# A change to a kernel

A Trainium2 kernel in raw Bass. Each change is traced through the code before it is run; then its result is given, and at the end why.

## The inputs

From the reference program:

~~~python
D_MODEL = 1024
BATCH = 1
SEQ = 256
DEPTH = 2
CHUNK = 64
N_MIXERS = 2
N_A = (DEPTH + 1) // 2
N_B = DEPTH // 2
NORM_EPS = 1e-6
MLA_HEADS = 8
QK_NOPE = 128
QK_ROPE = 64
QK_HEAD = QK_NOPE + QK_ROPE
V_HEAD = 128
Q_LORA = 384
KV_LORA = 256
ROPE_BASE = 10000.0
Q_BLOCK = 128
LRU_WIDTH = D_MODEL
LRU_HEADS = 8
LRU_BLOCK = LRU_WIDTH // LRU_HEADS
CONV_WIDTH = 4
LRU_C = 8.0
DENSE_FF = 2816
N_EXPERTS = 8
TOP_K = 2
EXPERT_FF = 3584
MAX_POS_OFFSET = 8192
kernel_name = "hybrid_mla_rglru_moe_stream_encoder"
~~~

The reference program's inputs, by name, type and shape:

~~~text
x: float32 [1, 256, 1024]
positions: int32 [1, 256]
norm_mix: float32 [2, 1024]
norm_ffn: float32 [2, 1024]
mla_w_in: float32 [1, 1024, 704]
mla_g_qa: float32 [1, 384]
mla_w_qb: float32 [1, 384, 1536]
mla_g_kva: float32 [1, 256]
mla_w_kvb: float32 [1, 256, 2048]
mla_g_qn: float32 [1, 192]
mla_g_kn: float32 [1, 192]
mla_w_o: float32 [1, 1024, 1024]
lru_w_in: float32 [1, 1024, 2048]
lru_b_in: float32 [1, 2048]
lru_conv_w: float32 [1, 4, 1024]
lru_conv_b: float32 [1, 1024]
lru_w_gate_a: float32 [1, 8, 128, 128]
lru_b_gate_a: float32 [1, 8, 128]
lru_w_gate_i: float32 [1, 8, 128, 128]
lru_b_gate_i: float32 [1, 8, 128]
lru_lambda: float32 [1, 1024]
lru_w_out: float32 [1, 1024, 1024]
lru_b_out: float32 [1, 1024]
ffn_w1: float32 [1, 1024, 2816]
ffn_w3: float32 [1, 1024, 2816]
ffn_w2: float32 [1, 2816, 1024]
moe_w_router: float32 [1, 1024, 8]
moe_b_router: float32 [1, 8]
moe_w1: float32 [1, 8, 1024, 3584]
moe_w3: float32 [1, 8, 1024, 3584]
moe_w2: float32 [1, 8, 3584, 1024]
~~~

## The kernel

This version passes the check below. Parts that the changes do not touch are left out, as marked.

~~~python
from contextlib import ExitStack
import numpy as np
import concourse.bass as bass
from concourse import mybir
ALU = mybir.AluOpType
ACT = mybir.ActivationFunctionType
AX = mybir.AxisListType
F32 = mybir.dt.float32
F32R = mybir.dt.float32r
I32 = mybir.dt.int32
U32 = mybir.dt.uint32
P = 128
BANK = 512
SBUF_BASE, SBUF_END = 16512, 229344
NORM_EPS = 1e-6
ROPE_BASE = 10000.0
UNIT = 2048
RAW_SLOTS = 14
ATT_SLOTS = 5
HI_SLOTS = 6
AHEAD = 5
MOE_AHEAD = 3
GROUP = 2
NEG = -1.0e30
MISS = 1000.0
# ... lines 26 to 31 left out
class Region:
    def __init__(self, nc, base, size):
        self.nc, self.base, self.at, self.end = nc, base, base, base + size
    def take(self, name, shape, dtype=F32):
        size = 4 * int(np.prod(shape[1:]))
        tensor = self.nc.alloc_sbuf_tensor_at(name, shape, dtype, offset=self.at)
        self.at += (size + 31) // 32 * 32
        assert self.at <= self.end, (name, self.at, self.end)
        return tensor
    def skip(self, size):
        part = Region(self.nc, self.at, size)
# ... lines 43 to 45 left out
class Chain:
    def __init__(self, engine, sem):
        self.engine, self.sem, self.count = engine, sem, 0
    def step(self, instruction):
        instruction.then_inc(self.sem, 1)
        self.count += 1
    def settle(self):
        self.engine.wait_ge(self.sem, self.count)
    def link(self, instruction):
        self.step(instruction)
        self.settle()
def encoder_trunk(nc, x, positions, norm_mix, norm_ffn, mla_w_in, mla_g_qa, mla_w_qb, mla_g_kva,
# ... lines 58 to 61 left out
    _, SEQ, D = x.shape
    TT = SEQ // P
    KD = D // P
# ... lines 65 to 68 left out
    NOPE = mla_w_kvb.shape[2] // HEADS - V_HEAD
# ... lines 70 to 75 left out
    LRU_HEADS, E = lru_w_gate_a.shape[1], moe_w1.shape[1]
# ... lines 77 to 102 left out
    LSTEPS = LRU_HEADS // 2
# ... lines 104 to 107 left out
    U_O = [add((0, rows_of(lru_w_out[0], 2 * s, 2))) for s in range(LSTEPS)]
# ... lines 109 to 131 left out
    N_BODY = len(body_units)
# ... lines 133 to 155 left out
    res = sbuf.take("residual", [P, TT, D])
    act_both = sbuf.take("act_both", [P, 2, KD * SEQ], F32R)
    act_hi, act_lo = act_both[:, 0, :], act_both[:, 1, :]
    mid = sbuf.skip(18432)
    raw_region = sbuf.skip(RAW_SLOTS * UNIT * 4)
    hi_region = sbuf.skip(HI_SLOTS * UNIT * 4)
# ... lines 162 to 167 left out
    ident = sbuf.take("ident", [P, P])
# ... lines 169 to 171 left out
    ones = sbuf.take("ones", [P, P])
    before = sbuf.take("before", [P, P])
    slot_ids = sbuf.take("slot_ids", [P, 2 * P])
    expert_ids = sbuf.take("expert_ids", [P, E])
    w_router = sbuf.take("w_router", [P, KD, E])
    b_router = sbuf.take("b_router", [P, E])
    sumsq = sbuf.take("sumsq", [P, 8])
    rstd = sbuf.take("rstd", [P, 8])
    minus_half = sbuf.take("minus_half", [P, 16])
    rank = sbuf.take("rank", [P, TT, E])
    gates = sbuf.take("gates", [P, TT, E, 2])
# ... lines 183 to 189 left out
    def over(base, size):
        return Region(nc, base, size)
# ... lines 192 to 211 left out
    homes = [m.at] + [raw_region.base + slot_of(N_PRE - RAW_SLOTS + s) * UNIT * 4 for s in range(KEPT)]
    xc, ra, iu, tm, ly_hi, ly_lo = [], [], [], [], [], []
    for s, home in enumerate(homes):
        m = over(home, UNIT * 4)
        for bufs, name in ((xc, "xb_conv"), (ra, "r_then_a"), (iu, "i_then_y"), (tm, "t_then_mult")):
            bufs.append(m.take(f"{name}{s}", [P, 2, SEQ]))
        ly_hi.append(over(home + 2048, 2048).take(f"lru_y_hi{s}", [P, 2, SEQ], F32R))
        ly_lo.append(over(home + 6144, 2048).take(f"lru_y_lo{s}", [P, 2, SEQ], F32R))
    a_squared = gate = xc
# ... lines 221 to 227 stand in the diff
    hT_hi = m.take("expert_hT_hi", [P, CHUNK], F32R)
    hT_lo = m.take("expert_hT_lo", [P, CHUNK], F32R)
    m = over(hi_region.base + MOE_AHEAD * UNIT * 4, (HI_SLOTS - MOE_AHEAD) * UNIT * 4)
    in_hi = m.take("expert_in_hi", [P, KD, GROUP * P], F32R)
# ... lines 232 to 237 stand in the diff
    hcat = far.take("hcat", [P, TT, CAT])
    lat_at = far.at
    lat_hi = far.take("latent_hi", [P, LAT, SEQ], F32R)
# ... lines 241 to 244 left out
    act_squares = over(far.at, 5120).take("act_key_squares", [P, KV_LORA + HEADS * NOPE])
    qT = far.take("qT_nope", [P, HEADS, SEQ])
    qrT = far.take("qT_rope", [P, HEADS, SEQ])
    squares = over(far.at, 5632).take("key_squares", [P, KV_LORA + 2 * ROPE + HEADS * NOPE])
# ... lines 249 to 282 left out
    with ctx:
        ps = ctx.enter_context(nc.psum_tensor("ps", [P, 8, BANK], F32))
        def sem(name):
            return ctx.enter_context(nc.semaphore(name))
# ... lines 287 to 289 left out
        unit_used = sem("unit_used")
# ... lines 291 to 297 left out
        sq_act, sq_dve = sem("sq_act"), sem("sq_dve")
        rstd_ready = sem("rstd_ready")
# ... lines 300 to 303 left out
        res_ready = sem("res_ready")
# ... lines 305 to 327 left out
        y_ready, y_hi_ready, y_lo_ready = sem("y_ready"), sem("y_hi_ready"), sem("y_lo_ready")
        lam_exp, lam_ready = sem("lam_exp"), sem("lam_ready")
        w_gained = sem("w_gained")
# ... lines 331 to 336 stand in the diff
        sel_ready, gathered, slots_picked = sem("sel_ready"), sem("gathered"), sem("slots_picked")
        in_hi_ready, in_lo_ready = sem("in_hi_ready"), sem("in_lo_ready")
        gate_col_ready, token_ready = sem("gate_col_ready"), sem("token_ready")
# ... lines 340 to 345 left out
        dve_own, pool_own, out_sem = sem("dve_own"), sem("pool_own"), sem("out_sem")
        R_PRE = 3 * 2 * TT
        block = ctx.enter_context(nc.Block())
        def experts(engine, body, prologue=None, last=None, extra=None):
# ... lines 350 to 365 left out
        def column(e):
            return slice(e, e + 1) if isinstance(e, int) else bass.ds(e, 1)
# ... lines 368 to 379 left out
        TURN_BANK = dict(zip(TURN_ORDER, (0, 1, 2, 3, 0, 1, 2, 3, 0, 4, 5, 1, 6, 7)))
# ... lines 381 to 384 left out
        def _(sp):
            sp.dma_start(rows[0:R_FFN, :], vectors[0][1]).then_inc(mix_landed, 16)
            for c in range(2):
                for i in range(TT):
                    at = slice(c * BANK, (c + 1) * BANK)
                    sp.dma_start(res[:, i, at], x[0, i * P:(i + 1) * P, at]).then_inc((x_landed, x2_landed)[c], 16)
            for g, parts in enumerate(units):
                if g <= N_ATT:
                    users = [u for u in range(g) if slot_of(u) == slot_of(g)]
                    if users:
                        sp.wait_ge(unit_used, users[-1] + 1)
# ... lines 396 to 403 left out
                else:
                    sp.wait_ge(unit_used, g - RAW_SLOTS + 1)
                for c0, src in parts:
                    n, w = src.shape[1], src.shape[2]
                    dst = raw[slot_of(g)][:, c0:c0 + n * w].rearrange("p (k n) -> p k n", k=n)
                    sp.dma_start(dst, src).then_inc(raw_landed[slot_of(g)], 16)
            def one_pass(base, d, e):
                one = slice(e, e + 1) if isinstance(e, int) else bass.ds(e, 1)
                w1, w3, w2 = (w[0, one] for w in (moe_w1, moe_w3, moe_w2))
                for u, (name, k0, n, c0, w) in enumerate(body_units):
                    src = {"w1": w1, "w3": w3, "w2": w2}[name][:, k0 * P:(k0 + n) * P, c0:c0 + w]
                    slot = slot_of(N_PRE + u)
                    dst = raw[slot][:, :].rearrange("p (k n) -> p k n", k=n)
                    if isinstance(base, int) and base + d * N_BODY + u < RAW_SLOTS:
                        sp.wait_ge(unit_used, min(N_PRE + u - RAW_SLOTS + KEPT + 1, N_PRE))
                    else:
                        sp.wait_ge(unit_used, base + (d * N_BODY + N_PRE + u - RAW_SLOTS + 1))
                    sp.dma_start(dst, src.rearrange("o (k p) n -> p (o k) n", p=P)).then_inc(raw_landed[slot], 16)
            def body(n, e, off):
                base = held(sp, n * N_BODY)
# ... lines 424 to 430 left out
        def _(pool):
            own = Chain(pool, pool_own)
            def power(dst, src, n, scale, bias, done):
                own.link(pool.tensor_scalar(dst, src, scale, bias, ALU.mult, ALU.add))
                pool.tensor_tensor(dst, dst, minus_half[:, 0:n], ALU.pow).then_inc(done, 1)
            def norm(i):
                pool.wait_ge(sq_act, i + 1)
                pool.wait_ge(sq_dve, i + 1)
# ... lines 439 to 441 left out
            pool.affine_select(out=ident[:], in_=ident[:], compare_op=ALU.not_equal, fill=1.0,
                               base=0, pattern=[[-1, P]], channel_multiplier=1).then_inc(const_ready, 1)
            for r, src in vectors[1:]:
                pool.dma_start(rows[r:r + src.shape[0], :], src).then_inc(vec_landed, 16)
# ... lines 446 to 450 left out
            pool.dma_start(w_router[:], moe_w_router[0].rearrange("(k p) e -> p k e", p=P)).then_inc(small_landed, 16)
# ... lines 452 to 459 left out
            own.step(pool.affine_select(out=before[:], in_=before[:], compare_op=ALU.is_gt, fill=0.0,
                                        base=0, pattern=[[1, P]], channel_multiplier=-1))
# ... lines 462 to 470 left out
            pool.memset(sumsq[:, 7:8], 0.0).then_inc(const_ready, 1)
# ... lines 472 to 474 left out
            pool.tensor_tensor(rstd[:, 2:6], rstd[:, 2:6], minus_half[:, 0:4], ALU.pow).then_inc(lat_rstd, 1)
            for half in range(2):
                pool.wait_ge(k_meaned, half + 1)
                at = rsh[:, 0, :].rearrange("p (i h) -> p i h", h=HEADS)[:, :, 4 * half:4 * half + 4]
                ms = ssh[:, 0, :].rearrange("p (i h) -> p i h", h=HEADS)[:, :, 4 * half:4 * half + 4]
                pool.tensor_tensor(at, ms, minus_half[:, 0:8].rearrange("p (i h) -> p i h", i=TT),
                                   ALU.pow).then_inc(head_rstd, 1)
            for j in range(PAIRS):
                pool.wait_ge(head_sq_act, HEADS + 2 * (j + 1))
                pool.wait_ge(head_sq, TT + 2 * (j + 1))
                at = rsh[:, 1, :].rearrange("p (i h) -> p i h", h=HEADS)[:, :, 2 * j:2 * j + 2]
                ms = ssh[:, 1, :].rearrange("p (i h) -> p i h", h=HEADS)[:, :, 2 * j:2 * j + 2]
# ... lines 487 to 494 stand in the diff
            pool.wait_ge(rows_stored, 16 * TT)
            pool.wait_ge(res_ready, R_PRE)
            for i in range(TT):
                pool.dma_start(out[0, i * P:(i + 1) * P, :], res[:, i, :]).then_inc(out_sem, 16)
# ... lines 499 to 546 left out
        def _(pe):
# ... lines 548 to 568 left out
            pe.transpose(ps[:, 0, 0:R_FFN], rows[0:R_FFN, :], ident[0:R_FFN, 0:R_FFN]).then_inc(rows_turned, 1)
            warm(6)
            def turn_norm(i):
                src = xn if i else res
# ... lines 573 to 585 left out
            def turn_latents(*chunks):
                for c in chunks:
                    bank, half = lat_place(c)
# ... lines 589 to 641 left out
            def turn(kind, p):
                bank = TURN_BANK[kind, p]
                for kk in range(1 if kind == "QR" else 2):
                    for i in range(TT):
                        if kind == "K":
                            src = kn[:, i, 2 * p + kk, :]
                        elif kind == "Q":
                            src = qn[:, i, 2 * p + kk, 0:NOPE]
                        else:
                            t, q = (kr, 2 * p + kk) if kind == "R" else (qr, p)
                            src = t[:, i, 2 * q:2 * q + 2, :].rearrange("p h d -> p (h d)")
# ... lines 653 to 709 left out
            def turn_probs(h):
# ... lines 711 to 715 left out
                for j in range(3):
                    ins = pe.transpose(ps[:, 4 + h % 2, j * P:(j + 1) * P], pr[h % 4][:, j * P:(j + 1) * P],
                                       ident[:])
                ins.then_inc(probs_turned, 1)
            def values(h):
# ... lines 721 to 724 left out
                    pe.wait_ge(kqT_dve, 6)
                    pe.wait_ge(kqT_act, 8)
                pe.matmul(ps[:, 6 + h % 2, 0:SEQ], vt[:, 0, h, :], prT[h % 2][:, 0:SEQ],
# ... lines 728 to 738 stand in the diff
                            ins.then_inc(unit_used if (i, c) == (TT - 1, 1) else sum_ready, 1)
                    return
                for kk in range(2):
                    for i in range(TT):
                        a = chunk_parts(kk, i)
                        for c in range(2):
                            ins = product(ps[:, 2 * i + c, :], a, cols_of(g, kk * D + c * BANK, BANK),
                                          first and kk == 0, False)
                ins.then_inc(unit_used, 1)
# ... lines 748 to 769 left out
            def ffn_up(g, s, which):
                use(g)
                for c in range(2):
                    bank = 4 + 2 * which + c
                    for k in range(KD):
# ... lines 775 to 777 left out
                        def whole():
                            return pe.matmul(ps[:, bank, :].rearrange("p (j t) -> p j t", j=2), w[0],
                                             act_both[:, :, k * SEQ:(k + 1) * SEQ], start=k == 0, stop=k == KD - 1)
# ... lines 781 to 785 left out
                ins.then_inc(unit_used, 1)
            def ffn_down(s):
                pe.wait_ge(f_lo_ready, s + 1)
                if s == 0:
                    pe.wait_ge(res_ready, 4)
# ... lines 791 to 807 left out
            def lru_in(g, bank, counted=True):
                use(g)
                for c in range(2):
                    for k in range(KD):
                        if g == U_X[0] and c == 0:
                            pe.wait_ge(act_lo_ready, 2 * KD + k + 1)
                        ins = product(ps[:, bank, c * SEQ:(c + 1) * SEQ],
# ... lines 815 to 824 stand in the diff
                pe.wait_ge(sig_ready, 4 * s)
                pe.wait_ge(xc_lo_ready, s + 1)
                for a in range(2):
# ... lines 828 to 832 left out
            def bias_rows():
                pe.wait_ge(res_ready, 8)
# ... lines 835 to 858 left out
            lru_gates(3, unit_used, 2)
# ... lines 860 to 864 left out
            bias_rows()
            lru_out(0)
            lru_out(1)
# ... lines 868 to 906 stand in the diff
                col = d * P
                first = n + d if isinstance(n, int) else None
                def split(u):
                    pe.wait_ge(lo_ready, u_base + (u0 + u + 1))
                def turn(t):
                    pe.wait_ge(h_ready, t_base + (t0 + t + 1))
                    if t == 0:
                        if first is None:
                            pe.wait_ge(token_ready, held(pe, n + 1))
                        else:
                            pe.wait_ge(token_ready, min(first + 2, E))
# ... lines 918 to 921 left out
                def pick_slots(e, c, number):
                    pe.wait_ge(sel_ready, held(pe, number * TT))
# ... lines 924 to 934 left out
                def up(table, t, first_bank):
                    c0, w = MCOLS[t]
                    for j in range(UPS[t]):
                        u = table[t, j]
                        split(u)
                        if t == 0 and table is M_W1:
                            if first is not None and first < GROUP:
# ... lines 942 to 945 left out
                        name, k0, nk, _, _ = body_units[u]
                        for k in range(nk):
                            kk = k0 + k
                            a = (in_hi[:, kk, col:col + P], in_lo[:, kk, col:col + P])
                            for b in range(w // BANK):
                                ins = product(ps[:, first_bank + b, :], a, cols_of(N_PRE + u, k * w + b * BANK, BANK),
                                              kk == 0, kk == KD - 1)
# ... lines 953 to 958 stand in the diff
                                pick_slots(first + 1, (first + 1) % GROUP, first + 2)
                        for turned in range(MSTEPS - 1):
                            if u == TURN_AT[turned]:
                                turn(turned)
                def down(t):
                    if t == 0 and not (isinstance(n, int) and n + d == 0):
                        pe.wait_ge(out_ready, h_base + h0)
                    for j in range(DOWNS[t]):
# ... lines 967 to 969 left out
                        last = kind == "last" and u == N_BODY - 1
# ... lines 971 to 977 left out
                        ins.then_inc(unit_used, 1)
# ... lines 979 to 1003 left out
        def _(act):
            split = [0]
            def hi(g):
# ... lines 1007 to 1009 left out
                if g >= HI_SLOTS:
                    act.wait_ge(unit_used, g - HI_SLOTS + 1)
                act.activation(w_hi[hi_slot(g)][:, 0:width[g]], raw[slot_of(g)][:, 0:width[g]],
                               ACT.Copy).then_inc(hi_ready, 1)
            def hi_piece(g, q):
                if q == 0:
# ... lines 1016 to 1018 left out
                    act.wait_ge(unit_used, g - HI_SLOTS + 1)
# ... lines 1020 to 1023 left out
            def norm_squares(i):
                if i == 0:
                    act.wait_ge(x_landed, 16 * TT)
                    act.wait_ge(x2_landed, 16 * TT)
                else:
                    act.wait_ge(res_ready, 4 * i - 2)
                act.activation(xn[:, 0, :], res[:, 0, :], ACT.Square, accum_out=sumsq[:, 0:1]).then_inc(sq_act, 1)
            def norm_apply(i):
                act.wait_ge(rstd_ready, i + 1)
                act.activation(xn[:, 0, :], res[:, 0, :], ACT.Copy, scale=rstd[:, 0:1]).then_inc(xn0_ready, 1)
            def norm_hi_block(i, gain, k):
                act.wait_ge(xn_turned, 4 * i + k // 2 + 1)
                act.activation(act_hi[:, k * SEQ:(k + 1) * SEQ], ps[:, 4 + k // 2, k % 2 * SEQ:(k % 2 + 1) * SEQ],
                               ACT.Copy, scale=cols[:, gain + k:gain + k + 1]).then_inc(act_hi_ready, 1)
# ... lines 1038 to 1062 left out
            def latent_hi(c, turned):
                act.wait_ge(lat_turned, turned)
                bank, half = lat_place(c)
# ... lines 1066 to 1074 left out
            act.activation(act_junk[:, 0:Q_LORA], hcat[:, 0, 0:Q_LORA], ACT.Square,
                           accum_out=sumsq[:, 2:3]).then_inc(cat_sq, 1)
            act.activation(act_squares[:, 0:KV_LORA], hcat[:, 0, Q_LORA:Q_LORA + KV_LORA], ACT.Square,
                           accum_out=sumsq[:, 4:5]).then_inc(cat_sq, 1)
# ... lines 1079 to 1083 left out
            def copy_keys(j):
                act.wait_ge(unit_used, U_KV[j] + 1)
                for c in range(2):
                    src = ps[:, 4 * j + c, :].rearrange("p (h d) -> p h d", h=2)
# ... lines 1088 to 1090 left out
            def copy_values(j):
                for c in range(2):
                    src = ps[:, 4 * j + c, :].rearrange("p (h d) -> p h d", h=2)
# ... lines 1094 to 1096 left out
            def key_squares(j):
                act.wait_ge(kv0_copied, 4 * j + 2)
                for h in range(4 * j, 4 * j + 4):
                    act.activation(act_squares[:, KV_LORA + h * NOPE:KV_LORA + (h + 1) * NOPE], kn[:, 0, h, :], ACT.Square,
                                   accum_out=ssh[:, 0, h:h + 1]).then_inc(head_sq_act, 1)
# ... lines 1102 to 1112 left out
            def query_squares(j):
                act.wait_ge(q_copied, 2 * j + 2)
                act.wait_ge(head_sq_act, HEADS + 2 * j)
                for h in range(2 * j, 2 * j + 2):
                    act.activation(act_junk[:, h % 2 * QK_HEAD:(h % 2 + 1) * QK_HEAD], qn[:, 0, h, :], ACT.Square,
                                   accum_out=ssh[:, 1, h:h + 1]).then_inc(head_sq_act, 1)
            def turned_copy(kind, p):
                act.wait_ge(kq_turned, TURN_ORDER.index((kind, p)) + 1)
                src = ps[:, TURN_BANK[kind, p], :].rearrange("p (a t) -> p a t", a=2)
# ... lines 1122 to 1156 left out
            def exps(h):
# ... lines 1158 to 1160 left out
                for i in range(TT):
                    at = slice(i * P, i * P + (i + 1) * P)
                    act.activation(pr[h % 4][:, at], ps[:, (h + 2) % 4, at], ACT.Exp, bias=smax[:, h, i:i + 1],
                                   scale=rsh[:, 1, i * HEADS + h:i * HEADS + h + 1],
                                   accum_out=ssum[:, h, i:i + 1]).then_inc(exp_ready, 1)
# ... lines 1166 to 1215 left out
            def x_work(s):
                act.wait_ge(unit_used, U_X[s] + 1)
# ... lines 1218 to 1223 left out
            def conv_hi(s):
                act.wait_ge(conv_ready, 2 * (s + 1))
                act.activation(lc_hi[:], xc[s][:], ACT.Copy).then_inc(xc_hi_ready, 1)
            def sigmoids(s):
                if s < LSTEPS - 1:
                    act.wait_ge(gates_done, s + 1)
                else:
                    act.wait_ge(unit_used, U_G[0] + 1)
# ... lines 1232 to 1247 left out
            def gelu(s):
                act.wait_ge(unit_used, U_G[s] + 1)
# ... lines 1250 to 1253 left out
            def out_hi(s):
                act.wait_ge(y_ready, s + 1)
                act.activation(ly_hi[s][:], iu[s][:], ACT.Copy).then_inc(y_hi_ready, 1)
# ... lines 1257 to 1276 left out
            hi(U_O[1])
            for s in range(LSTEPS):
# ... lines 1279 to 1282 left out
            hi(U_O[2])
            out_hi(0)
            out_hi(1)
            gelu(3)
            out_hi(2)
            hi(U_O[3])
# ... lines 1289 to 1307 stand in the diff
                    act.activation(in_hi[:, 4 * b:4 * (b + 1), c * P:(c + 1) * P],
                                   ps[:, 2 + b, :].rearrange("p (k t) -> p k t", k=4), ACT.Copy).then_inc(in_hi_ready, 1)
            def take_in():
                per = BANK // (GROUP * P)
                for b in range(IN_BANKS):
                    act.wait_ge(gathered, b + 1)
                    act.activation(in_hi[:, per * b:per * (b + 1), :], ps[:, b, :].rearrange("p (k t) -> p k t", k=per),
                                   ACT.Copy).then_inc(in_hi_ready, 1)
            def one_pass(bases, d, l_base, kind):
                u_base, t_base, v_base, h_base, n = bases
                u0, t0, v0, h0 = d * N_BODY + N_PRE, d * MSTEPS, d * TURNS, d * 2
                first = n + d if isinstance(n, int) else None
                def hi_of(u):
# ... lines 1321 to 1323 left out
                    act.wait_ge(unit_used, u_base + (u0 + u - MOE_AHEAD + 1))
                    act.activation(w_hi[hi_slot(N_PRE + u)][:], raw[slot][:], ACT.Copy).then_inc(hi_ready, 1)
                def silu(t):
                    w = MCOLS[t][1]
                    act.wait_ge(unit_used, u_base + (u0 + M_W1[t, UPS[t] - 1] + 1))
                    act.activation(e_h[:, 0:w], ps[:, 0:w // BANK, :].rearrange("p b n -> p (b n)"),
                                   ACT.Silu).then_inc(silu_ready, 1)
                def turned(t):
                    for b in range(MCOLS[t][1] // BANK):
                        act.wait_ge(h_turned, v_base + (v0 + 2 * t + b + 1))
                        act.activation(hT_hi[:, b * BANK:(b + 1) * BANK], ps[:, 6 + b, :], ACT.Copy).then_inc(hT_hi_ready, 1)
# ... lines 1335 to 1353 left out
                if kind != "last":
                    act.wait_ge(unit_used, u_base + (u0 + N_BODY))
# ... lines 1356 to 1358 left out
                for b in range(2):
                    if kind == "last":
                        act.wait_ge(*((half_summed, 1), (unit_used, u_base + (u0 + N_BODY)))[b])
# ... lines 1362 to 1376 left out
        def _(dve):
# ... lines 1378 to 1395 left out
            def norm_scale(i):
                if i == 0:
                    dve.wait_ge(x_landed, 16 * TT)
                    dve.wait_ge(x2_landed, 16 * TT)
                else:
                    dve.wait_ge(res_ready, 4 * i)
                dve.tensor_tensor_reduce(xn[:, 1, :], res[:, 1, :], res[:, 1, :], 1.0, 0.0, ALU.mult, ALU.add,
                                         sumsq[:, 1:2]).then_inc(sq_dve, 1)
# ... lines 1404 to 1458 left out
            def latent_lo(n):
                c = LAT_ORDER[n]
                bank, half = lat_place(c)
# ... lines 1462 to 1510 left out
            def copy_keys(j):
                dve.wait_ge(unit_used, U_KV[j] + 1)
                for c in range(2):
                    src = ps[:, 4 * j + 2 + c, :].rearrange("p (h d) -> p h d", h=2)
# ... lines 1515 to 1517 left out
            def copy_values(j):
                for c in range(2):
                    src = ps[:, 4 * j + 2 + c, :].rearrange("p (h d) -> p h d", h=2)
# ... lines 1521 to 1561 left out
            def turned_copy(kind, p):
                dve.wait_ge(kq_turned, TURN_ORDER.index((kind, p)) + 1)
                src = ps[:, TURN_BANK[kind, p], :].rearrange("p (a t) -> p a t", a=2)
# ... lines 1565 to 1629 left out
            def add_residual(last_unit, n):
                for i in range(TT):
                    for c in range(2):
                        if (i, c) == (TT - 1, 1):
                            dve.wait_ge(unit_used, last_unit + 1)
# ... lines 1635 to 1637 left out
                        dve.tensor_tensor(res[:, i, at], res[:, i, at], ps[:, 2 * i + c, :], ALU.add).then_inc(res_ready, 1)
# ... lines 1639 to 1649 left out
            def sum_a(s):
                dve.wait_ge(unit_used, U_F1[s] + 1)
                fold(f_h[s % 2], 4).then_inc(f_a_summed, 1)
            def f_mult(s):
                h = f_h[s % 2][:]
                dve.wait_ge(unit_used, U_F3[s] + 1)
# ... lines 1656 to 1686 left out
            own.step(dve.tensor_scalar(decay[:, 0, :], d[:], -8.0, None, ALU.mult))
# ... lines 1688 to 1694 left out
                    lo(U_F1[s] + AHEAD + 2)
            add_residual(U_F2[FSTEPS - 1], 1)
            norm_scale(2)
# ... lines 1698 to 1703 stand in the diff
                for c in range(2):
                    h = 2 * s + c
                    def tap(j):
                        return cols[:, R_CW + j * KD + h:R_CW + j * KD + h + 1]
                    own.step(dve.tensor_scalar(xc[s][:, c, :], xpad[:, c, 0:SEQ], tap(0), cols[:, R_CB + h:R_CB + h + 1],
                                               ALU.mult, ALU.add))
                own.settle()
                for j in range(1, 4):
                    for c in range(2):
# ... lines 1713 to 1716 left out
                        ins.then_inc(conv_ready, 1) if j == 3 else own.step(ins)
# ... lines 1718 to 1771 left out
            lo(U_O[2])
            out_lo(1)
            gate_out(3)
            out_lo(2)
            lo(U_O[3])
            out_lo(3)
# ... lines 1778 to 1801 stand in the diff
                own.step(dve.max(top[:, i, :], logits[:, i, :]))
            own.settle()
            for i in range(TT):
                own.step(dve.max_index(ridx[:, i, :], top[:, i, :], logits[:, i, :]))
            dve.tensor_tensor(diff[:, :, 0:1], top[:, :, 1:2], top[:, :, 0:1], ALU.subtract).then_inc(top_ready, 1)
            own.settle()
            own.link(dve.tensor_copy(idx_f[:], ridx[:]))
# ... lines 1809 to 1828 stand in the diff
                for i in range(TT):
                    dve.tensor_scalar(sel[:, i, c * P:(c + 1) * P], slot_ids[:, off:off + P], rank[:, i, column(e)], None,
                                      ALU.is_equal).then_inc(sel_ready, 1)
# ... lines 1832 to 1846 left out
            def take_in():
                per = BANK // (GROUP * P)
                for b in range(IN_BANKS):
                    dve.wait_ge(in_hi_ready, b + 1)
                    at = slice(per * b, per * (b + 1))
                    dve.tensor_tensor(in_lo[:, at, :], ps[:, b, :].rearrange("p (k t) -> p k t", k=per),
                                      in_hi[:, at, :].bitcast(F32), ALU.subtract).then_inc(in_lo_ready, 1)
            def one_pass(bases, d, e, off, kind):
                u_base, t_base, v_base, h_base, n = bases
                u0, t0, v0, h0 = d * N_BODY + N_PRE, d * MSTEPS, d * TURNS, d * 2
                first = n + d if isinstance(n, int) else None
# ... lines 1858 to 1862 left out
                def mult(t):
                    w = MCOLS[t][1]
                    dve.wait_ge(unit_used, u_base + (u0 + M_W3[t, UPS[t] - 1] + 1))
# ... lines 1866 to 1882 left out
                for u in range(MOE_AHEAD, N_BODY):
# ... lines 1884 to 1887 left out
                    if done == M_W3[0, UPS[0] - 1]:
# ... lines 1889 to 1891 left out
                        elif first is not None and first + 1 < E:
                            take_slots(first + 2, (first + 1) % GROUP, first)
# ... lines 1894 to 1899 left out
                if first is not None and GROUP <= first + 1 < E:
                    take_rows(2 * (first + 1), (first + 1) % GROUP)
                if kind in ("mid", "next"):
                    for u in range(MOE_AHEAD - 1):
                        lo_of(N_BODY + u)
# ... lines 1905 to 1914 stand in the diff
                own.settle()
                dve.tensor_copy(top_experts[:], key_at[:]).then_inc(keys_sorted, 1)
            def group(n, e, off, kind):
# ... lines 1918 to 1920 left out
            experts(dve, lambda n, e, off: group(n, e, off, "next"), first_tokens,
                    lambda n, e, off: group(n, e, off, "last"),
# ... lines 1923 to 1943 left out
~~~

## The check

Each version is built for the chip and then run in the instruction-level simulator with its race detector on. The run must end, and the outputs must be finite and agree with the reference within bounds. A version can fail by a data race, a semaphore race, a deadlock, NaN or inf, wrong values, a read of memory that it has not written, or a refusal by the build. The simulator fills memory that was never written with NaN and refuses most reads of bytes that still belong to an earlier tile.

## Change 1, to the kernel above

~~~diff
--- before.py
+++ after.py
@@ -221,7 +221,8 @@
     m = over(mid.base, 18432)
     rx = m.take("router_x", [P, TT, D])
     rxT = m.take("router_xT", [P, KD, SEQ])
-    rsm = [m.take(f"router_small{i}", [P, TT, 8]) for i in range(10)]
+    rsm = [m.take(f"router_small{i}", [P, TT + (i == 6), 8]) for i in range(10)]
+    logits_T = m.take("logits_T", [P, SEQ])
     ridx = m.take("router_idx", [P, TT, 8], U32)
     m = over(mid.base, 18432)
     e_h = m.take("expert_h", [P, CHUNK])
@@ -232,6 +233,7 @@
     in_lo = m.take("expert_in_lo", [P, KD, GROUP * P], F32R)
     sel = m.take("select", [P, TT, GROUP * P], F32R)
     fetched_x = m.take("fetched_rows", [P, D])
+    row_squares = [over(hi_region.base + (MOE_AHEAD + i) * UNIT * 4, 4 * D).take(f"row_squares{i}", [P, D]) for i in range(TT)]
     m = over(mid.base + 18432 - 4096, 4096)
     y_out = m.take("expert_out", [P, D])
     far = over(raw_region.base + ATT_SLOTS * UNIT * 4, (RAW_SLOTS - ATT_SLOTS) * UNIT * 4)
@@ -331,6 +333,7 @@
         gain_rows, rx_ready, rx_turned, rxT_ready = (
             sem("gain_rows"), sem("rx_ready"), sem("rx_turned"), sem("rxT_ready"))
         tok_hi_ready, tok_lo_ready = sem("tok_hi_ready"), sem("tok_lo_ready")
+        logits_summed, logits_copied, gates_set = sem("logits_summed"), sem("logits_copied"), sem("gates_set")
         logits_ready, top_ready, top_exp, mask_ready, ranks_ready, routed = (
             sem("logits_ready"), sem("top_ready"), sem("top_exp"), sem("mask_ready"),
             sem("ranks_ready"), sem("routed"))
@@ -487,8 +490,11 @@
                 own.link(pool.tensor_scalar(at, ms, 1.0, QK_HEAD * NORM_EPS, ALU.mult, ALU.add))
                 pool.tensor_tensor(at, at, minus_half[:, 0:4].rearrange("p (i h) -> p i h", i=TT),
                                    ALU.pow).then_inc(q_rstd, 1)
-            for i in range(1, 4):
+            for i in range(1, 3):
                 norm(i)
+            for i, squared in enumerate((sq_act, sq_dve)):
+                pool.wait_ge(squared, 4)
+                power(rstd[:, i:i + 1], sumsq[:, i:i + 1], 1, 1.0 / D, NORM_EPS, rstd_ready)
             pool.wait_ge(rx_ready, 2 * TT)
             for i in range(TT):
                 pool.dma_start(normed[i * P:(i + 1) * P, :], rx[:, i, :]).then_inc(rows_stored, 16)
@@ -728,11 +734,13 @@
                           start=True, stop=False)
                 pe.matmul(ps[:, 6 + h % 2, P:SEQ], vt[:, 1, h, :], prT[h % 2][:, SEQ:3 * P],
                           start=False, stop=True).then_inc(pv_ready, 1)
-            def into_residual(g, chunk_parts, first, last):
+            def into_residual(g, chunk_parts, first, last, ahead=None):
                 use(g)
                 if last:
                     for i in range(TT):
                         for c in range(2):
+                            if ahead and (i, c) == (TT - 1, 1):
+                                ahead()
                             for kk in range(2):
                                 ins = product(ps[:, 2 * i + c, :], chunk_parts(kk, i),
                                               cols_of(g, kk * D + c * BANK, BANK), first and kk == 0, kk == 1)
@@ -815,10 +823,19 @@
                                       cols_of(g, k * 256 + c * P, P), tokens(k), k == 0, k == KD - 1)
                 if counted:
                     ins.then_inc(unit_used, 1)
+            def turn_rows(i, c):
+                pe.wait_ge(res_ready, R_PRE - 2 * TT + 2 * i + c + 1)
+                for k in range(4):
+                    ins = pe.transpose(ps[:, 2 * i + c, k * P:(k + 1) * P], res[:, i, c * BANK + k * P:c * BANK + (k + 1) * P],
+                                       ident[:])
+                ins.then_inc(rx_turned, 1)
+            def first_rows():
+                turn_rows(0, 0)
+                turn_rows(0, 1)
             def lru_out(s):
                 pe.wait_ge(y_lo_ready, s + 1)
                 into_residual(U_O[s], lambda kk, i: (ly_hi[s][:, kk, i * P:(i + 1) * P], ly_lo[s][:, kk, i * P:(i + 1) * P]),
-                              False, s == LSTEPS - 1)
+                              False, s == LSTEPS - 1, first_rows)
             def lru_gates(s, done, count):
                 if s == 0:
                     use(U_GA)
@@ -868,39 +885,62 @@
             gain_row_blocks()
             lru_out(2)
             lru_out(3)
-            pe.wait_ge(res_ready, R_PRE)
-            for b in range(KD // 2):
-                for kk in range(2):
-                    for i in range(TT):
-                        ins = pe.transpose(ps[:, b, kk * SEQ + i * P:kk * SEQ + (i + 1) * P],
-                                           res[:, i, (2 * b + kk) * P:(2 * b + kk + 1) * P], ident[:])
-                ins.then_inc(rx_turned, 1)
+            def expert_logits(i):
+                for k in range(KD):
+                    pe.wait_ge(rxT_ready, 2 * i + k // 4 + 1)
+                    ins = pe.matmul(ps[0:E, 7, (1 + i) * P:(2 + i) * P], w_router[:, k, :], rxT[:, k, i * P:(i + 1) * P],
+                                    start=k == 0, stop=k == KD - 1)
+                ins.then_inc(logits_summed, 1)
+            def turn_logits(i):
+                pe.wait_ge(logits_copied, i + 1)
+                pe.transpose(ps[:, 7, (4 + i) * E:(5 + i) * E], logits_T[0:E, i * P:(i + 1) * P],
+                             ident[0:E, 0:E]).then_inc(logits_ready, 1)
+            def keep_warm(n):
+                for _ in range(n):
+                    pe.transpose(ps[:, 7, 3 * P:4 * P], ident[:], ident[:])
+            turn_rows(1, 0)
             pe.wait_ge(w_gained, KD)
-            for i in range(TT):
-                for k in range(KD):
-                    pe.wait_ge(rxT_ready, k // 2 + 1)
-                    ins = pe.matmul(ps[:, 6, i * E:(i + 1) * E], rxT[:, k, i * P:(i + 1) * P], w_router[:, k, :],
-                                    start=k == 0, stop=k == KD - 1)
-            ins.then_inc(logits_ready, 1)
+            expert_logits(0)
+            turn_rows(1, 1)
+            turn_logits(0)
+            expert_logits(1)
+            turn_logits(1)
+            keep_warm(14)
             chosen = rsm[6]
             pe.wait_ge(mask_ready, 1)
-            pe.matmul(ps[:, 7, 0:E], before[:], chosen[:, 0, :], start=True, stop=True)
-            pe.matmul(ps[:, 7, E:2 * E], ones[:], chosen[:, 0, :], start=True, stop=False)
-            pe.matmul(ps[:, 7, E:2 * E], before[:], chosen[:, 1, :], start=False, stop=True)
-            pe.matmul(ps[:, 7, 2 * E:3 * E], ones[:], chosen[:, 0, :], start=True, stop=False)
-            pe.matmul(ps[:, 7, 2 * E:3 * E], ones[:], chosen[:, 1, :], start=False,
-                      stop=True).then_inc(ranks_ready, 1)
+            pe.matmul(ps[:, 7, 0:3 * E].rearrange("p (n e) -> p n e", e=E), before[:], chosen[:], start=True, stop=False)
+            pe.matmul(ps[:, 7, E:3 * E].rearrange("p (n e) -> p n e", e=E), ones[:],
+                      chosen[:, 0, :].unsqueeze(1).to_broadcast([P, 2, E]), start=False, stop=False)
+            pe.matmul(ps[:, 7, 2 * E:3 * E], ones[:], chosen[:, 1, :], start=False, stop=True).then_inc(ranks_ready, 1)
+            keep_warm(12)
             def gather():
-                pe.wait_ge(sel_ready, GROUP * TT)
                 per = BANK // (GROUP * P)
-                for k in range(KD):
-                    for j, src in enumerate((act_hi, act_lo)):
-                        for i in range(TT):
-                            ins = pe.matmul(ps[:, k // per, k % per * GROUP * P:(k % per + 1) * GROUP * P],
-                                            src[:, i * D + k * P:i * D + (k + 1) * P], sel[:, i, :],
-                                            start=j == 0 and i == 0, stop=j == 1 and i == TT - 1)
+                def term(part, i, k, first=False, last=False):
+                    return pe.matmul(ps[:, k // per, k % per * GROUP * P:(k % per + 1) * GROUP * P],
+                                     part[:, i * D + k * P:i * D + (k + 1) * P], sel[:, i, :],
+                                     start=first and k % per == 0, stop=last)
+                def whole(k, ins):
                     if k % per == per - 1:
                         ins.then_inc(gathered, 1)
+                half = range(KD // 2)
+                pe.wait_ge(sel_ready, GROUP)
+                pe.wait_ge(tok_hi_ready, 1)
+                pe.wait_ge(tok_lo_ready, 1)
+                for k in half:
+                    term(act_hi, 0, k, first=True)
+                    term(act_lo, 0, k)
+                pe.wait_ge(sel_ready, GROUP * TT)
+                pe.wait_ge(tok_hi_ready, TT)
+                for k in half:
+                    term(act_hi, 1, k)
+                pe.wait_ge(tok_lo_ready, TT)
+                for k in half:
+                    whole(k, term(act_lo, 1, k, last=True))
+                for k in range(KD // 2, KD):
+                    term(act_hi, 0, k, first=True)
+                    term(act_lo, 0, k)
+                    term(act_hi, 1, k)
+                    whole(k, term(act_lo, 1, k, last=True))
             def one_pass(bases, d, e, kind):
                 u_base, t_base, v_base, h_base, n = bases
                 u0, t0, v0, h0 = d * N_BODY + N_PRE, d * MSTEPS, d * TURNS, d * 2
@@ -953,6 +993,7 @@
                         ins.then_inc(unit_used, 1)
                         if u == M_W3[0, UPS[0] - 1]:
                             if first == 0:
+                                pe.wait_ge(gates_set, 1)
                                 for c in range(GROUP):
                                     pick_slots(c, c, GROUP)
                             elif first is not None and first + 1 < E:
@@ -1289,19 +1330,28 @@
             out_hi(3)
             for g in range(MOE_AHEAD):
                 hi(N_PRE + g)
-            norm_squares(3)
-            act.wait_ge(sq_act, 4)
-            act.wait_ge(sq_dve, 4)
-            for b in range(KD // 2):
-                act.wait_ge(rx_turned, b + 1)
-                act.activation(rxT[:, 2 * b:2 * b + 2, :], ps[:, b, :].rearrange("p (k t) -> p k t", k=2),
-                               ACT.Copy).then_inc(rxT_ready, 1)
+            act.wait_ge(res_ready, R_PRE - 2)
+            act.wait_ge(unit_used, U_O[1] + 1)
+            act.activation(row_squares[0][:], res[:, 0, :], ACT.Square, accum_out=sumsq[:, 0:1]).then_inc(sq_act, 1)
+            def rows_T(i, c):
+                act.wait_ge(rx_turned, 2 * i + c + 1)
+                act.activation(rxT[:, 4 * c:4 * (c + 1), i * P:(i + 1) * P],
+                               ps[:, 2 * i + c, :].rearrange("p (k t) -> p k t", k=4), ACT.Copy).then_inc(rxT_ready, 1)
+            def copy_logits(i):
+                act.wait_ge(logits_summed, i + 1)
+                act.activation(logits_T[0:E, i * P:(i + 1) * P], ps[0:E, 7, (1 + i) * P:(2 + i) * P],
+                               ACT.Copy).then_inc(logits_copied, 1)
+            rows_T(0, 0)
+            rows_T(0, 1)
+            rows_T(1, 0)
+            copy_logits(0)
+            rows_T(1, 1)
+            copy_logits(1)
             for i in range(TT):
                 act.wait_ge(rx_ready, 2 * (i + 1))
                 act.activation(act_hi[:, i * D:(i + 1) * D], rx[:, i, :], ACT.Copy).then_inc(tok_hi_ready, 1)
             act.wait_ge(top_ready, 1)
             act.activation(rsm[3][:, :, 0:1], rsm[2][:, :, 0:1], ACT.Exp).then_inc(top_exp, 1)
-            act.wait_ge(routed, 1)
             def take_rows(count, c):
                 for b in range(2):
                     act.wait_ge(in_turned, held(act, count + (b + 1)))
@@ -1698,6 +1748,7 @@
             norm_apply(2)
             norm_lo(2, R_MIX + KD)
             lo(U_F1[FSTEPS - 1] + AHEAD + 2)
+            own.step(dve.memset(rsm[6][:, TT, :], 0.0))
             own.link(dve.memset(xpad[:, :, 0:3], 0.0))
             def conv(s):
                 dve.wait_ge(xb_ready, 2 * (s + 1))
@@ -1778,24 +1829,26 @@
             for g in range(MOE_AHEAD):
                 lo(N_PRE + g)
             add_residual(U_O[LSTEPS - 1], 2)
-            norm_scale(3)
-            dve.wait_ge(rstd_ready, 4)
+            dve.wait_ge(res_ready, R_PRE)
+            dve.tensor_tensor_reduce(row_squares[1][:], res[:, 1, :], res[:, 1, :], 1.0, 0.0, ALU.mult, ALU.add,
+                                     sumsq[:, 1:2]).then_inc(sq_dve, 1)
             dve.wait_ge(gain_rows, 1)
             for i in range(TT):
+                dve.wait_ge(rstd_ready, 4 + i)
                 for c in range(2):
                     at = slice(c * BANK, (c + 1) * BANK)
                     dve.scalar_tensor_tensor(out=rx[:, i, at], in0=res[:, i, at], scalar=rstd[:, i:i + 1],
                                              in1=ps[:, 4 + c, :], op0=ALU.mult, op1=ALU.mult).then_inc(rx_ready, 1)
-            for i in range(TT):
+            def token_lo(i):
                 dve.wait_ge(tok_hi_ready, i + 1)
                 at = slice(i * D, (i + 1) * D)
                 dve.tensor_tensor(act_lo[:, at], rx[:, i, :], act_hi[:, at].bitcast(F32),
                                   ALU.subtract).then_inc(tok_lo_ready, 1)
             logits, top, diff, ediff, first, second, chosen, weight, idx_f, tmp = rsm
             shape = [P, TT, E]
-            dve.wait_ge(logits_ready, 1)
+            dve.wait_ge(logits_ready, TT)
             for i in range(TT):
-                own.step(dve.scalar_tensor_tensor(out=logits[:, i, :], in0=ps[:, 6, i * E:(i + 1) * E],
+                own.step(dve.scalar_tensor_tensor(out=logits[:, i, :], in0=ps[:, 7, (4 + i) * E:(5 + i) * E],
                                                   scalar=rstd[:, i:i + 1], in1=b_router[:], op0=ALU.mult, op1=ALU.add))
             own.settle()
             for i in range(TT):
@@ -1809,20 +1862,25 @@
             ids = expert_ids[:].unsqueeze(1).to_broadcast(shape)
             own.step(dve.tensor_tensor(first[:], ids, idx_f[:, :, 0:1].to_broadcast(shape), ALU.is_equal))
             own.link(dve.tensor_tensor(second[:], ids, idx_f[:, :, 1:2].to_broadcast(shape), ALU.is_equal))
-            dve.tensor_tensor(chosen[:], first[:], second[:], ALU.add).then_inc(mask_ready, 1)
+            dve.tensor_tensor(chosen[:, 0:TT], first[:], second[:], ALU.add).then_inc(mask_ready, 1)
+            token_lo(0)
+            dve.wait_ge(ranks_ready, 1)
+            own.link(dve.tensor_scalar(tmp[:], ps[:, 7, 0:TT * E].rearrange("p (i e) -> p i e", e=E), MISS, None, ALU.add))
+            own.link(dve.tensor_tensor(tmp[:], tmp[:], chosen[:, 0:TT], ALU.mult))
+            own.step(dve.tensor_scalar(rank[:], tmp[:], -MISS, None, ALU.add))
+            own.settle()
+            for i in range(TT):
+                for c in range(GROUP):
+                    dve.tensor_scalar(sel[:, i, c * P:(c + 1) * P], slot_ids[:, 0:P], rank[:, i, column(c)], None,
+                                      ALU.is_equal).then_inc(sel_ready, 1)
+            token_lo(1)
             dve.wait_ge(top_exp, 1)
             own.link(dve.tensor_scalar(weight[:, :, 0:1], ediff[:, :, 0:1], 1.0, None, ALU.add))
             own.link(dve.reciprocal(weight[:, :, 0:1], weight[:, :, 0:1]))
             own.link(dve.tensor_tensor(weight[:, :, 1:2], weight[:, :, 0:1], ediff[:, :, 0:1], ALU.mult))
             own.step(dve.tensor_tensor(first[:], first[:], weight[:, :, 0:1].to_broadcast(shape), ALU.mult))
             own.link(dve.tensor_tensor(second[:], second[:], weight[:, :, 1:2].to_broadcast(shape), ALU.mult))
-            own.step(dve.tensor_tensor(gates[:, :, :, 0], first[:], second[:], ALU.add))
-            dve.wait_ge(ranks_ready, 1)
-            own.link(dve.tensor_scalar(tmp[:], ps[:, 7, 0:TT * E].rearrange("p (i e) -> p i e", e=E), MISS, None, ALU.add))
-            own.link(dve.tensor_tensor(tmp[:], tmp[:], chosen[:], ALU.mult))
-            own.step(dve.tensor_scalar(rank[:], tmp[:], -MISS, None, ALU.add))
-            own.settle()
-            dve.wait_ge(tok_lo_ready, 2)
+            dve.tensor_tensor(gates[:, :, :, 0], first[:], second[:], ALU.add).then_inc(gates_set, 1)
             dve.scalar_tensor_tensor(out=keys[:], in0=ps[:, 7, 2 * E:3 * E], scalar=float(E), in1=expert_ids[:],
                                      op0=ALU.mult, op1=ALU.add).then_inc(routed, 1)
             def select(e, c, off):
@@ -1905,10 +1963,8 @@
                 if kind in ("mid", "next"):
                     lo_of(N_BODY + MOE_AHEAD - 1)
             def first_tokens():
+                take_in()
                 dve.wait_ge(routed, 1)
-                for c in range(GROUP):
-                    select(c, c, 0)
-                take_in()
                 own.link(dve.max(keys_down[:], keys[:]))
                 own.step(dve.max_index(key_at[:], keys_down[:], keys[:]))
                 own.step(dve.tensor_copy(top_keys[:], keys_down[:]))
~~~

### Trace

1. Hunks.
- Memory: `rsm[6]` grows to [P,3,8]. New `logits_T` [P,256] in `mid`. New `row_squares[i]` in hi slots 3 and 4, over `in_hi` and `in_lo`.
- New semaphores `logits_summed`, `logits_copied`, `gates_set`.
- Pool: norm 3 becomes two `power` calls, one per row block.
- PE: `ahead` hook in `into_residual`; `turn_rows(i,c)` into bank 2i+c; logits, transposes, `keep_warm` and ranks in bank 7; `gather` reordered; `gates_set` wait before `pick_slots`.
- ACT: square into `row_squares[0]`, `rows_T`, `copy_logits`; `act.wait_ge(routed, 1)` removed.
- DVE: memset of `rsm[6][:, TT, :]`; reduce into `row_squares[1]`; logits from bank 7; rank and `sel` moved up; `token_lo`; `first_tokens` reordered.

2. Space in `mid`: `rx` 8192 + `rxT` 8192 = 16384; nine small tensors 576, `rsm[6]` 96, giving 17056; `logits_T` 1024 gives 18080; `ridx` 64 gives 18144 ≤ 18432. It fits. `rsm[6]` starts at 16384 + 6·64 = 16768, so its zero row lies at bytes 16832 to 16863.

3. Does the zero row survive? The memset is issued before `xpad` is cleared, ahead of the whole LRU phase. `homes[0] = m.at` holds an 8192-byte home for `xc[0]`, `ra[0]`, `iu[0]`, `tm[0]`, `ly_hi[0]`, `ly_lo[0]`. If `m` is a region over `mid`, the home starts at or below 10240 and covers 16832 only if it starts above 8640. The LRU buffers before it (`xpad` about 2072 bytes, `lc_hi` 2048, a matching low part 2048) would put it near 6200, ending near 14400. The definition of `m` is left out, so this stays open. Earlier FFN use of those bytes is also left out; DVE has passed `add_residual(U_F2[...])` by then, which follows PE's last FFN unit.

4. `turn_rows`. R_PRE = 12, so the waits are 9, 10, 11, 12, matching `add_residual` for (0,0), (0,1), (1,0), (1,1). Each count follows DVE's read of bank 2i+c and its write of that `res` block, so the transposes overwrite a bank already consumed. Deadlock at `ahead`? PE waits for 9 and 10 before product (1,1). DVE needs only `sum_ready` for those, which PE has raised. But DVE first runs `lo(N_PRE+g)`, g = 0..2; ACT's `hi(g)` waits `unit_used ≥ g − 6 + 1`, at most N_PRE − 3, while U_O[3] makes the count N_PRE. So the needed count lies earlier, and no cycle shows. Only the last `lru_out` calls `ahead`, since `last` gates it.

5. `row_squares`. With U_O the last four units, slots 3, 4 hold MoE-relative positions: slots 0 to 2 take N_PRE..N_PRE+2, so U_O[3] sits in slot 5, U_O[2] in 4, U_O[1] in 3, if slots cycle mod 6. ACT waits `unit_used ≥ U_O[1]+1` before writing slot 3, which frees it. DVE writes slot 4 after its `add_residual` waited `unit_used ≥ U_O[3]+1`. ACT's own earlier write of slot 3 is ordered through PE's use. Later `in_hi` writes wait `gathered`, which follows both squares through `rstd_ready`, `rx_ready`, `tok_*`. `sel` lies in slot 5 (8192+8192 in), written by DVE after U_O[3] was used.

6. Pool. `sq_act` reaches 4 with the new square, `sq_dve` 4 with the reduce. `rstd_ready` is 3 after norms 0 to 2, then 4 and 5, raised by one engine with different columns; DVE waits `4 + i`. ACT's wait `R_PRE − 2` = 10 covers `res[:, 0, :]`. The second `power` waits on `sq_dve`, and touches column 1 only.

7. `rxT` writes lost the waits on `sq_act`, `sq_dve`. Those protected `xn`, which norm 3 no longer writes. `rows_T` waits `rx_turned`; PE's `expert_logits(i)` waits `2i + k//4 + 1`, the right block. Does `rxT` or `rx` overlap buffers PE still reads in product (1,1)? `rows_T(0,0)` can run while PE reads `ly_*[3]`, whose home is in `raw_region`. `rx` writes follow `res_ready` 12.

8. Bank 7, PE against ACT. `expert_logits(0)` writes columns 128..255, partitions 0..7. ACT reads after `logits_summed` 1. PE meanwhile runs `turn_rows(1,1)` in bank 3, then waits `logits_copied` 1 before its next bank 7 write. `expert_logits(1)` follows that wait, and `turn_logits(1)` waits `logits_copied` 2. Ordered. The start flag of `expert_logits(1)` clears bits, not data, so columns 32..39 from `turn_logits(0)` keep their values.

9. Bank 7, PE against DVE. After `turn_logits(1)` raises `logits_ready` to 2, PE issues `keep_warm(14)`: transposes into `ps[:, 7, 384:512]`, all 128 partitions, with no wait. DVE passes `dve.wait_ge(logits_ready, TT)` and reads `ps[:, 7, 32:48]`, same bank, all quadrants. Does anything hold DVE until the fourteen transposes finish? No increment follows them, and PE's next wait is `mask_ready`, which DVE raises after those reads. The Trainium skill, page "PSUM — Partial Sum Buffer", states that two engines on one bank and quadrant collide even at disjoint columns. The two accesses are unordered.

10. The same shape recurs: the last rank matmul raises `ranks_ready`, then `keep_warm(12)` writes bank 7 columns 384..511, while DVE, after `wait_ge(ranks_ready, 1)`, reads `ps[:, 7, 0:16]`. Nothing orders these. The later `keys` read of columns 16..23 follows `token_lo(1)` and is likewise tied to no count after the transposes. The byte ranges are disjoint, so a detector working on bytes would not flag steps 9 and 10; one working on banks would.

11. Rank values. The first matmul writes before·c0, before·c1, before·0; the second adds ones·c0 to columns 8..23; the third adds ones·c1 to 16..23. This matches the old three sums, given the zero row of step 3.

12. `gather`. per = 2. By the written bits alone, `start` only at even k clears the bank's bits; odd k finds its bits clear and overwrites, later terms add. `sel_ready` 2 covers i = 0, both c; 4 covers i = 1. `tok_hi_ready` and `tok_lo_ready` waits match. Banks 0 to 3 were read by `rows_T`, ordered through `rxT_ready` 4. `gathered` rises in bank order 0 to 3.

13. DVE neighbours. `own.link(tmp·chosen)` reads `chosen` written with `mask_ready`; the wait on `ranks_ready` follows PE's wait on `mask_ready`, which orders it. `token_lo(1)` precedes use of `first`, whose earlier read is ordered the same way. `keys` is read after `wait_ge(routed, 1)`. Whether a later PE write to bank 7 (`pick_slots`, `turn`) is ordered after the `keys` read, now that `gates_set` rises before it, depends on lines left out.

14. Weighing. No deadlock, space or value fault shows in the printed lines. The unordered PE writes to bank 7 from `keep_warm` against DVE's reads of logits (step 9) and ranks (step 10) hold on every schedule, the first at `logits_ready` 2. Open points are the zero row and the `keys` read. The forecast is a PSUM bank conflict reported as a data race, with a pass possible if disjoint columns go unflagged.

Verdict before the run: it fails with a data race (chance of passing: 36 in 100).

### Result

The version failed with a data race.

~~~text
PsumBankConflict: PSUM bank conflict (core 0): DVE READ(ps) and the earlier PE WRITE(ps) both use PSUM bank 7, partitions 0-31, and nothing orders them: the earlier instruction is PE instruction #2088 and engine DVE is only synchronized with PE instructions through #2074.
Prior Instruction I-3951 :  PE Matmult out=[dt.float32@ps_set+3968:[[4096, 128], [1, 128]]] in=[dt.float32@ident_85_set:[[128, 128], [1, 128]], dt.float32@ident_85_set:[[128, 128], [1, 128]]] start_tensor_calc=True stop_tensor_calc=True is_transpose=True tile_size=(128, 128) tile_position=(0, 0) 
Current Instruction I-12637 : DVE TensorScalarPtr wait:S[logits_ready]>=2 out=[dt.float32@router_small0_162_set:[[16, 128], [1, 8]]] in=[dt.float32@ps_set+3616:[[4096, 128], [1, 8]], dt.float32@rstd_101_set:[[8, 128], [1, 1]], dt.float32@b_router_99_set:[[8, 128], [1, 8]]] op0=AluOpType.mult reverse0=False op1=AluOpType.add reverse1=False apply_transpose=False is_tensor_scalar_addr=False is_scalar_tensor_tensor=True is_tensor_tensor_scan=False negate_second_output=False  update:S[dve_own]++1
~~~

## Why change 1 failed

Another version passed the same check. Against the failing version:

~~~diff
--- before.py
+++ after.py
@@ -897,7 +897,7 @@
                              ident[0:E, 0:E]).then_inc(logits_ready, 1)
             def keep_warm(n):
                 for _ in range(n):
-                    pe.transpose(ps[:, 7, 3 * P:4 * P], ident[:], ident[:])
+                    pe.transpose(ps[:, 6, 0:P], ident[:], ident[:])
             turn_rows(1, 0)
             pe.wait_ge(w_gained, KD)
             expert_logits(0)
@@ -918,7 +918,7 @@
                 def term(part, i, k, first=False, last=False):
                     return pe.matmul(ps[:, k // per, k % per * GROUP * P:(k % per + 1) * GROUP * P],
                                      part[:, i * D + k * P:i * D + (k + 1) * P], sel[:, i, :],
-                                     start=first and k % per == 0, stop=last)
+                                     start=first and k % per == 0, stop=last and k % per == per - 1)
                 def whole(k, ins):
                     if k % per == per - 1:
                         ins.then_inc(gathered, 1)
~~~

The cause is the target of `keep_warm`: `pe.transpose(ps[:, 7, 3 * P:4 * P], ident[:], ident[:])`. `turn_logits(1)` raises `logits_ready` to 2, and PE then issues `keep_warm(14)` with no wait before it and no increment after it. DVE passes `dve.wait_ge(logits_ready, TT)` and reads `ps[:, 7, (4 + i) * E:(5 + i) * E]`.

The numbers match. Offset 3968 = 7·512 + 384 is the warm transpose, and 3616 = 7·512 + 32 is the logits block of i = 0. DVE is synchronized through #2074; #2088 lies 14 instructions later, the last warm transpose.

Columns 384..511 and 32..39 are disjoint. The deciding rule comes from the Trainium skill, page "PSUM — Partial Sum Buffer": two engines on one bank and quadrant collide even at disjoint columns. The message applies the same unit, bank 7, partitions 0-31.

The repair sends the transposes to `ps[:, 6, 0:P]`. This change moved the logits out of bank 6, so no printed router line reads it. That is a cure, and it serves `keep_warm(12)` too. The passing version also narrows `stop` in `term` to `last and k % per == per - 1`. That line writes banks 0 to 3 and plays no part in the reported conflict; no run shows whether it is needed by itself. By the same page, an overlap on a chip raises `PSUM_COLLISION` and readers mostly get wrong data; not run.

The trace in hindsight. Step 9 decided it, naming both accesses and the bank rule; the message confirms the pair. The doubt in step 10 is settled: the detector works by bank and quadrant. The second conflict, `keep_warm(12)` against the rank read, is gone in the passing version.

Step 6 says the second `power` "touches column 1 only"; it also reads `minus_half[:, 0:1]`, column 0.

Steps 3 (place of `homes[0]`), 5 (slot cycling) and 4 (waits inside `lo`) rested on left-out lines. The passing version keeps the memset, `row_squares` and the `keys` read, so the simulator accepts the open points of steps 3 and 13; on a chip, not run.

To carry over. When a change adds filler transposes or matmuls to keep PE warm, check their PSUM bank against every ACT or DVE access released by the increment just before them. Disjoint columns in the same bank and quadrant do not separate two engines.
